# Two-layer latent-attention and retention transformer with Strassen-style feed-forward and gated projection

A Trainium2 kernel in Tile, and a series of changes to it. Each change is traced through the code, then its result is given.

The Python code runs a cost model (Model) and a set of generators (Pipe) while it traces, and the order in which the generators emit instructions is the program order from which all dependencies are drawn. Each layer normalises h, runs attention and retention, adds the output projection, and then runs a feed-forward part of eight blocks whose matrix products use seven sub-products of Strassen type on fp16 high and low halves. load_group and put build the seven weight units on GpSimd, ScalarE and VectorE, while ff1_unit, ff2_unit and gate_unit issue the matmuls and poll the pipe between them. Tag "t" has 12 slots, which room and hold ration, and each PSUM pool has two banks. Flags such as W["t"], sets such as fin and x3done, and the modelled times decide when one generator may issue behind another.

## The inputs

The reference program's inputs, by name, type and shape:

~~~text
x_prompt: float32 [1, 1024, 1024]
x_sample: float32 [1, 32, 1024]
cache_ckv: float32 [2, 1, 256, 256]
cache_krope: float32 [2, 1, 256, 32]
state_ret: float32 [2, 1, 8, 32, 64]
p_prompt: float32 [2, 1, 1024, 256]
p_sample: float32 [2, 1, 32, 256]
norm_mix_w: float32 [2, 1024]
w_in: float32 [2, 1024, 2208]
q_norm_w: float32 [2, 384]
w_uq: float32 [2, 384, 768]
kv_norm_w: float32 [2, 256]
w_ukv: float32 [2, 256, 1024]
ret_gn_w: float32 [2, 512]
w_out: float32 [2, 1024, 1024]
norm_ffn_w: float32 [2, 1024]
w_ff1: float32 [2, 1024, 4096]
w_ff2: float32 [2, 4096, 1024]
norm_ple_w: float32 [2, 1024]
w_ple_gate: float32 [2, 1024, 1024]
w_ple_proj: float32 [2, 256, 1024]
final_norm_w: float32 [1024]
~~~

## The kernel

This version passes the check below. Parts that the changes do not touch are left out, as marked.

~~~python
import heapq
import math
from contextlib import ExitStack
import numpy as np
import concourse.bass as bass
import concourse.tile as tile
from concourse import mybir
from concourse._compat import with_exitstack
from concourse.masks import make_identity
F16 = mybir.dt.float16
F32 = mybir.dt.float32
AF = mybir.ActivationFunctionType
ALU = mybir.AluOpType
AX = mybir.AxisListType
P = 128
D = 1024
SEQ = 1024
DSEQ = 32
PAST = 256
NTOK = SEQ + DSEQ
DEPTH = 2
KT = D // P
QL = 384
KVL = 256
RP = 32
NH = 8
NOPE = 64
DV = 64
RDK = 32
EPS = 1e-6
PLE = 256
DFF = 4096
SA = 32.0
SW = 64.0
UN = 1.0 / (SA * SW)
SQ = 2.0
SK = 8.0
SV = 16.0
SP = math.log(1024.0)
SCALE = (NOPE + RP) ** -0.5
ESC = SCALE / (SQ * SK)
RQ = 4.0
RK = 8.0
RO = RQ * RK * SV
SST = RK * SV
WARM = 44
TILES = [(i * P, P) for i in range(SEQ // P)] + [(SEQ, DSEQ)]
GROUPS = [(0, 384), (384, 384), (768, 288)]
HALF = NTOK // 2
PG = [(i * 176, 176) for i in range(3)]
PW = [(i * 264, 264) for i in range(2)]
PROD = {1: 0, 2: 1, 3: 6, 4: 2, 5: 3, 6: 4, 7: 5}
C_COS, C_SIN, C_DEC, C_G128, C_GIN, C_GP, C_GS, C_MASK, C_N = 0, 288, 576, 592, 594, 596, 598, 600, 728
H_BLK, H_A, H_B, H_N = 0, 512, 640, 704
V_MIX, V_FFN, V_PLE, V_GN, V_L = 0, 8, 16, 24, 28
V_FIN = DEPTH * V_L
V_N = V_FIN + 8
U_Q, U_KV, U_UQ, U_RET, U_UKV, U_OUT, U_FF1, U_FF2, U_GATE, U_PROJ = 0, 8, 16, 22, 46, 50, 66, 130, 194, 210
U_L = 214
class Model:
    COST = {"dve": (0.07, 1 / 960), "act": (0.13, 1 / 1350), "pool": (0.1, 1 / 480)}
    LAG = {"dve": 0.17, "act": 0.16, "pool": 0.08, "pe": 0.24}
    def __init__(self):
        self.free = {"dve": 0.0, "act": 0.0, "pool": 0.0, "pe": 0.0, "dma": 0.0}
        self.write = {}
        self.read = {}
        self.used = {}
        self.pool = {}
    def new(self, tag, bufs, tile):
        ago = self.pool.setdefault(tag, [])
        ts = sorted((self.used.get(n, 0.0) for n in ago), reverse=True)
        if len(ts) >= bufs:
            self.read[tile.name] = {(0, 1 << 30): (ts[bufs - 1], "")}
        ago.append(tile.name)
        del ago[:-4 * bufs]
        return tile
# ... lines 77 to 92 left out
    def late(table, ap, eng):
        d = table.get(ap.name)
        if not d:
            return 0.0
        t = 0.0
        for lo, hi in Model.spans(ap):
            for (a, b), (x, by) in d.items():
                if x > t and by != eng and a <= hi and lo <= b:
                    t = x
        return t
    def ready(self, eng, ins, outs=()):
        t = 0.0
        for ap in ins:
            t = max(t, self.late(self.write, ap, eng))
        for ap in outs:
            t = max(t, self.late(self.write, ap, eng), self.late(self.read, ap, eng))
        return t
    def run(self, eng, ins, outs, cost, lag=None, start=0.0):
        t = max(start, self.free[eng], self.ready(eng, ins, outs))
        self.free[eng] = e = t + cost
        lag = self.LAG[eng] if lag is None else lag
        for table, aps in ((self.read, ins), (self.write, outs)):
            for ap in aps:
                d = table.setdefault(ap.name, {})
                for sp in self.spans(ap):
                    if sp not in d or d[sp][0] <= e + lag:
                        d[sp] = (e + lag, eng)
                self.used[ap.name] = max(e + lag, self.used.get(ap.name, 0.0))
        return e
class Op:
    def __init__(self, engine, name, args, kw, lead=0.3):
        self.engine, self.name, self.args, self.kw, self.lead = engine, name, args, kw, lead
    def when(self):
        ins, outs, _ = self.engine.parts(self.args, self.kw)
        m = self.engine.model
        return max(m.ready(self.engine.kind, ins, outs), m.free[self.engine.kind]) - self.lead
    def emit(self):
        getattr(self.engine, self.name)(*self.args, **self.kw)
class Need:
    def __init__(self, model, *aps, lead=0.0):
        self.model, self.aps, self.lead = model, aps, lead
    def when(self):
        return self.model.ready("pe", self.aps) - self.lead
    def emit(self):
        pass
class Engine:
    def __init__(self, engine, kind, model, keep, ordered):
        self.engine, self.kind, self.model, self.keep, self.ordered = engine, kind, model, keep, ordered
        self.q = Lazy(self)
    @staticmethod
    def parts(args, kw):
        aps = [a for a in args if isinstance(a, bass.AP)]
        out = kw["out"] if "out" in kw else aps.pop(0)
        ins = aps + [a for k, a in kw.items() if k not in ("out", "accum_out") and isinstance(a, bass.AP)]
        outs = [out] + ([kw["accum_out"]] if "accum_out" in kw else [])
        return ins, outs, max(a.free_size() if callable(a.free_size) else a.free_size for a in ins + [out])
    def __getattr__(self, name):
        f = getattr(self.engine, name)
        def emit(*args, **kw):
            ins, outs, n = self.parts([a.ap() if not isinstance(a, bass.AP) and hasattr(a, "mls") else a for a in args], kw)
            c0, c1 = Model.COST[self.kind]
            self.model.run(self.kind, ins, outs, c0 + n * c1)
            x = f(*args, **kw)
            if self.ordered[0]:
                self.keep(x)
            return x
        return emit
class Lazy:
    def __init__(self, engine):
        self.engine = engine
    def __getattr__(self, name):
        return lambda *args, lead=0.3, **kw: Op(self.engine, name, args, kw, lead)
class Pipe:
    def __init__(self):
        self.now = 0.0
        self.n = 0
        self.q = []
    def push(self, t, gen, op):
        heapq.heappush(self.q, (t, self.n, gen, op))
        self.n += 1
    def spawn(self, gen, delay=0.0):
        self.push(self.now + delay, gen, None)
    def _step(self):
        t, _, gen, op = heapq.heappop(self.q)
        self.now = now = max(self.now, t)
        while True:
# ... lines 179 to 192 left out
            if isinstance(op, (int, float)):
                self.push((self.now if self.now > now else max(t, now - 1.5)) + op, gen, None)
                return
    def poll(self):
        while self.q and self.q[0][0] <= self.now:
            self._step()
    def wait(self, done):
        t = self.now
        while not done():
            self._step()
            if self.now - t > 500:
                raise RuntimeError("no progress")
    def drain(self):
        while self.q:
            self._step()
    def later(self, *steps):
        def run():
            for x in steps:
                if callable(x):
                    x()
                else:
                    yield x
        self.spawn(run())
@with_exitstack
def kernel_body(ctx, tc, xT, pT, wts, vecs, qnw, kvnw, cf, ch, cckT, ckrT, st_in,
                       yT, ckv_p, kr_p, st_p, ckv_s, kr_s, st_s):
    nc = tc.nc
    cpool = ctx.enter_context(tc.tile_pool(name="cpool", bufs=1))
    arena = ctx.enter_context(tc.tile_pool(name="arena", bufs=24))
    wpool = ctx.enter_context(tc.tile_pool(name="wpool", bufs=14))
    spool = ctx.enter_context(tc.tile_pool(name="spool", bufs=2))
    tpool = ctx.enter_context(tc.tile_pool(name="tpool", bufs=12))
    ppool = ctx.enter_context(tc.tile_pool(name="ppool", bufs=2))
    mpool = ctx.enter_context(tc.tile_pool(name="mpool", bufs=8))
    ps_mm = ctx.enter_context(tc.tile_pool(name="ps_mm", bufs=2, space=bass.MemoryType.PSUM))
    ps_mx = ctx.enter_context(tc.tile_pool(name="ps_mx", bufs=2, space=bass.MemoryType.PSUM))
    ps_st = ctx.enter_context(tc.tile_pool(name="ps_st", bufs=2, space=bass.MemoryType.PSUM))
    ps_o = ctx.enter_context(tc.tile_pool(name="ps_o", bufs=2, space=bass.MemoryType.PSUM))
    pipe = Pipe()
    model = Model()
    def bank(kind):
        pool = {"mm": ps_mm, "mx": ps_mx, "st": ps_st, "o": ps_o}[kind]
        return model.new(kind, 2, pool.tile([P, 512], F32, tag=kind, name=kind))
    def slot(name):
        return arena.tile([P, 2, NTOK], F16, tag="a", name=name)
    def T(name="t"):
        return model.new("t", 12, tpool.tile([P, HALF], F32, tag="t", name=name))
    live = [0]
    def hold(n):
        live[0] += n
    def room(n):
        return live[0] + n <= 11
    def U2(name="u"):
        u = T(name)
        return u[:, 0:256], u[:, 256:512]
    def PT(name="p"):
        return model.new("t", 12, tpool.tile([P, 2, 512], F16, tag="t", name=name))
    def M(name="m"):
        return mpool.tile([P, 16], F32, tag="m", name=name)
    keep = tc.keep_in_program_order
    ordered = [False]
    dve, act, pool = (Engine(e, k, model, keep, ordered)
                      for e, k in ((nc.vector, "dve"), (nc.scalar, "act"), (nc.gpsimd, "pool")))
    def dma(out, in_):
        model.run("dma", [in_], [out], in_.nbytes() / 180e3 + 0.05, 2.0, pipe.now)
        nc.sync.dma_start(out=out, in_=in_)
    def pe(out, ins, cost):
        pipe.now = model.run("pe", ins, [out], cost)
    def mm(out, lhsT, rhs, start, stop, skip=False):
        keep(nc.tensor.matmul(out, lhsT, rhs, start=start, stop=stop, skip_group_check=skip))
        n = 1
        for d in rhs.shape[1:]:
            n *= d
        pe(out, (lhsT, rhs), max(25.0, (4 if rhs.dtype == F32 else 1) * n / 2.4 + 2.5) / 1000.0)
    def tr(out, in_, ident):
        keep(nc.tensor.transpose(out, in_, ident))
        pe(out, (in_, ident), 0.11)
    h = cpool.tile([P, KT, NTOK], F32, name="h")
    vec = cpool.tile([P, V_N], F32, name="vec")
    c = cpool.tile([P, C_N], F32, name="c")
    c16 = cpool.tile([P, H_N], F16, name="c16")
    wfirst = []
    for g0, gn in [(0, P), (P, P), (2 * P, 384), (640, 416)]:
# ... lines 276 to 279 left out
        if g0 == P:
            for k in range(KT):
                if k % 2 == 0:
                    stage = arena.tile([P, 2, 528], F32, tag="a", name="stage")
# ... lines 284 to 287 left out
    id32 = cpool.tile([P, P], F32, name="id32")
    make_identity(nc, id32)
    id16 = cpool.tile([P, P], F16, name="id16")
    dve.tensor_copy(id16, id32)
    ones = cpool.tile([P, P], F32, name="ones")
    dve.memset(ones, 1.0)
    pw = cpool.tile([P, 8], F32, name="pw")
# ... lines 295 to 301 left out
    def vcol(i):
        return vec[:, i:i + 1]
    def split_a(hi, lo, src, scale):
        act.activation(hi, src, AF.Copy, scale=scale)
        dve.scalar_tensor_tensor(lo, src, scale, hi, op0=ALU.mult, op1=ALU.subtract)
    wcount = [0]
    def load_unit(layer, u, n=512, s=None, w=None):
        if s is None:
            s = spool.tile([P, 512], F32, tag="s", name="s")
            dma(out=s[:, :n], in_=wts[layer, u, :, 0:n])
        if w is None:
            w = wpool.tile([P, 2, 512], F16, tag="w", name="w")
# ... lines 314 to 320 left out
        return w
    def three(ps, pairs, start=True, stop=True, poll=False):
        n = len(pairs)
        for i, (ah, al, bh, bl) in enumerate(pairs):
            mm(ps, ah, bh, start=(start and i == 0), stop=False)
            mm(ps, ah, bl, start=False, stop=False)
            mm(ps, al, bh, start=False, stop=(stop and i == n - 1))
            if poll and i < n - 1:
                pipe.poll()
    def rstd_small(dst, src, n, eps, rows):
        pool.tensor_scalar(src[:rows, :n], src[:rows, :n], eps, None, op0=ALU.add)
        pool.tensor_tensor(dst[:rows, :n], src[:rows, :n], pw[:rows, :n], op=ALU.pow)
    def norm_first(t, xs):
        t0, tn = TILES[t]
        sq = [T("sq0"), T("sq1")]
        sv = [a[:, :512].rearrange("p (k n) -> p k n", k=4)[:, :, :tn] for a in sq]
        for i in range(2):
            act.activation(sv[i], h[:, 4 * i:4 * i + 4, t0:t0 + tn], AF.Square)
        yield
        ps = bank("mx")
# ... lines 341 to 348 left out
        pb = bank("mx")
        mm(pb[:, :tn], ones[:tn, :], diag[:tn, :tn], start=True, stop=True)
        ys = [T("y0"), T("y1")]
        for k in range(KT):
            y = ys[k // 4][:, (k % 4) * P:(k % 4) * P + tn]
            dve.scalar_tensor_tensor(y, h[:, k, t0:t0 + tn], vcol(V_MIX + k), pb[:, :tn],
                                           op0=ALU.mult, op1=ALU.mult)
            hi = xs[k][:, 0, t0:t0 + tn]
            act.activation(hi, y, AF.Copy, scale=1.0)
            pool.tensor_tensor(xs[k][:, 1, t0:t0 + tn], y, hi, op=ALU.subtract)
        yield
    def halves(a):
        return a.rearrange("p (s t) -> p s t", s=2)
    def norm_chain(g, wbase, done, xs=None, ops=None, final=None, fin=None):
        a, w = PG[g]
        n = 2 * w
        yield lambda: room(4)
        hold(4)
        acc = [T("acc0"), T("acc1")]
        left = [2]
        def squares(z):
            ac = acc[z]
            for k in range(z, KT, 2):
                yield lambda: fin is None or k in fin
                hv = halves(h[:, k])[:, :, a:a + w]
                if k < 2:
                    yield act.q.activation(halves(ac[:, :n]), hv, AF.Square)
                else:
                    sq = T("sq")
                    yield act.q.activation(halves(sq[:, :n]), hv, AF.Square)
                    yield dve.q.tensor_tensor(ac[:, :n], ac[:, :n], sq[:, :n], op=ALU.add)
            left[0] -= 1
        for z in range(2):
            pipe.spawn(squares(z))
        yield lambda: left[0] == 0
        hold(-2)
        yield Need(model, acc[0][:, :n], acc[1][:, :n])
        tl = [(o, min(P, n - o)) for o in range(0, n, P)]
        nt = len(tl)
        ps = bank("mx")
        rs = M("rs")
        pool.memset(rs, 1.0)
        for j, (o, tn) in enumerate(tl):
            mm(ps[:tn, j:j + 1], acc[0][:, o:o + tn], ones[:, 0:1], start=True, stop=False)
            mm(ps[:tn, j:j + 1], acc[1][:, o:o + tn], ones[:, 0:1], start=False, stop=True)
        hold(-2)
        lr = tl[-1][1]
        yield dve.q.tensor_scalar(rs[:, :nt - 1], ps[:, :nt - 1], 1.0 / D, EPS, op0=ALU.mult, op1=ALU.add)
        yield dve.q.tensor_scalar(rs[:lr, nt - 1:nt], ps[:lr, nt - 1:nt], 1.0 / D, EPS, op0=ALU.mult, op1=ALU.add)
        yield pool.q.tensor_tensor(rs[:, 4:4 + nt], rs[:, :nt], pw[:, :nt], op=ALU.pow)
        yield lambda: room(2)
        hold(2)
        diag = T("diag")
# ... lines 402 to 412 left out
        rbv = halves(rb[:, :n])
        left = [KT if ops is None else KT // 2]
        def one(k):
            y = T("y")
            yield dve.q.scalar_tensor_tensor(halves(y[:, :n]), hv(k), vcol(wbase + k), rbv, op0=ALU.mult, op1=ALU.mult)
            if final is not None:
                dma(out=halves(final[k * P:(k + 1) * P])[:, :, a:a + w], in_=halves(y[:, :n]))
            else:
                hi, lo = (halves(xs[k][:, i])[:, :, a:a + w] for i in range(2))
                yield act.q.activation(hi, halves(y[:, :n]), AF.Copy, scale=1.0)
                yield (dve if k % 2 else pool).q.tensor_tensor(lo, halves(y[:, :n]), hi, op=ALU.subtract)
            hold(-1)
            left[0] -= 1
        def four(k):
            R1, R2, R3 = T("r1"), T("r2"), T("r3")
            for kk, r in ((k, R1), (k + 4, R2)):
                yield dve.q.scalar_tensor_tensor(halves(r[:, :n]), hv(kk), vcol(wbase + kk), rbv, op0=ALU.mult, op1=ALU.mult)
            y11, y21, s3, y12, y22, s1 = (r[:, i * w:i * w + w] for r in (R1, R2) for i in range(3))
            s2, s4 = R3[:, :w], R3[:, w:2 * w]
            yield dve.q.tensor_tensor(s1, y21, y22, op=ALU.add)
            yield dve.q.tensor_tensor(s3, y11, y21, op=ALU.subtract)
            parts = [4]
            def split(*args):
                yield from split_ops(ops[k], *args)
                parts[0] -= 1
            pipe.spawn(split((0, 5), R1.rearrange("p (o t) -> p o t", o=3)[:, ::2], a, w, pool))
            yield pool.q.tensor_tensor(s2, s1, y11, op=ALU.subtract)
            pipe.spawn(split((3,), s1, a, w, dve))
            yield pool.q.tensor_tensor(s4, y12, s2, op=ALU.subtract)
            pipe.spawn(split((4, 6), halves(R3[:, :n]), a, w, dve))
            pipe.spawn(split((1, 2), halves(R2[:, :n]), a, w, pool))
            yield lambda: parts[0] == 0
            hold(-3)
            left[0] -= 1
        for k in range(left[0]):
            need = 1 if ops is None else 3
            yield lambda: room(need)
            hold(need)
            pipe.spawn(one(k) if ops is None else four(k))
        yield lambda: left[0] == 0
        hold(-1)
        done.add(g)
    def split_ops(op, which, src, a, w, eng):
        if len(which) == 2:
            sl = op["p"][which]
            hi, lo = sl[:, 0, :, a:a + w], sl[:, 1, :, a:a + w]
        else:
            sl = op["o"][which[0]]
            hi, lo = sl[:, 0, a:a + w], sl[:, 1, a:a + w]
        yield act.q.activation(hi, src, AF.Copy, scale=1.0)
        yield eng.q.tensor_tensor(lo, src, hi, op=ALU.subtract)
        for o in which:
            op["n"][o].update(range(a // 88, (a + w) // 88))
    PAIRS_X = ((0, 5), (1, 2), (4, 6), (3,))
    PAIRS_R = ((0, 1), (2, 3), (4, 5), (6,))
    def operands(name, nk, pairs):
        out, single = [], None
        for k in range(nk):
            op = {"p": {}, "o": {}, "n": [set() for _ in range(7)]}
            for pr in pairs:
                if len(pr) == 2 or k % 2 == 0:
                    sl = slot(f"{name}{k}{pr[0]}").rearrange("p a (o t) -> p a o t", o=2)
                if len(pr) == 2:
                    op["p"][pr] = sl
                    op["o"][pr[0]], op["o"][pr[1]] = sl[:, :, 0], sl[:, :, 1]
                else:
                    single = sl if k % 2 == 0 else single
                    op["o"][pr[0]] = single[:, :, k % 2]
            out.append(op)
        return out
    def stage(layer, u):
        b11 = spool.tile([P, 512], F32, tag="s", name="s")
        dma(out=b11, in_=wts[layer, u])
        st2 = arena.tile([P, 2, HALF], F32, tag="a", name="stage")
        dma(out=st2[:, :, :512], in_=wts[layer, u + 2:u + 4].rearrange("u p n -> p u n"))
        b21 = spool.tile([P, 512], F32, tag="s", name="s")
        dma(out=b21, in_=wts[layer, u + 1])
        return b11, b21, st2[:, 0, :512], st2[:, 1, :512]
    wlive = [0]
    def put(W, i, src):
        yield lambda: wlive[0] < 14
        wlive[0] += 1
        w = wpool.tile([P, 2, 512], F16, tag="w", name="w")
        yield act.q.activation(w[:, 0], src, AF.Copy, scale=SW, lead=0.1)
        yield dve.q.scalar_tensor_tensor(w[:, 1], src, SW, w[:, 0], op0=ALU.mult, op1=ALU.subtract, lead=0.1)
        W[i] = w
    def load_group(W, staged, gap, after):
        b11, b21, b12, b22 = staged
        yield lambda: room(2)
        hold(2)
        t1, t2 = T("t1")[:, :512], T("t2")[:, :512]
        def ops():
            yield pool.q.tensor_tensor(t1, b12, b11, op=ALU.subtract)
            yield pool.q.tensor_tensor(t2, b22, t1, op=ALU.subtract)
            W["t"] = True
            yield lambda: 2 in W
            yield pool.q.tensor_tensor(b21, b21, t2, op=ALU.subtract)
            yield pool.q.tensor_tensor(b12, b22, b12, op=ALU.subtract)
            W["b"] = True
        pipe.spawn(ops())
        for i, src in ((1, b11), (2, b21), (5, t1), (6, t2), (3, b22), (7, b12), (4, b21)):
            if i == 5:
                yield lambda: "t" in W
            if i == 7:
                yield lambda: "b" in W
            yield from put(W, i, src)
        hold(-2)
        after()
    def ready(i, W, X, a, w):
        cols = set(range(a // 88, (a + w) // 88))
        return i in W and all(cols <= x["n"][PROD[i]] for x in X)
    def prod(ps, i, W, o, X, a, w, start):
        n = len(X)
        pipe.wait(lambda: ready(i, W, X, a, w))
        for k in range(n):
            wh, wl = (W[i][:, z, o + k * P:o + k * P + P] for z in range(2))
            xh, xl = (X[k]["o"][PROD[i]][:, z, a:a + w] for z in range(2))
            mm(ps[:, :w], wh, xh, start=start and k == 0, stop=False, skip=not start)
            mm(ps[:, :w], wh, xl, start=False, stop=False, skip=not start)
            mm(ps[:, :w], wl, xh, start=False, stop=k == n - 1, skip=not start)
            if k < n - 1:
                pipe.poll()
    tail = [None]
    def flush():
        f, tail[0] = tail[0], None
        if f:
            f()
    def arrive(W, X, a, w):
        if not ready(1, W, X, a, w):
            flush()
        pipe.wait(lambda: ready(1, W, X, a, w))
    acnt = [0]
    def abank():
        acnt[0] += 1
        return bank("o" if acnt[0] % 2 else "st")
    def stt(out, a, s, b, op0=ALU.mult, op1=ALU.add, eng=None):
        (eng or dve).scalar_tensor_tensor(out, a, s, b, op0=op0, op1=op1)
    def unit_c(W, X, a, w, A, t1, c12, c22, c21, f11, fm, f22, f12, f21, free=0):
        E, F = bank("mm"), bank("mx")
        prod(A, 1, W, 0, X, a, w, True)
        act.activation(t1, A[:, :w], AF.Copy, scale=UN)
        pipe.poll()
        flush()
        prod(E, 6, W, 0, X, a, w, True)
        stt(c12, E[:, :w], UN, t1)
        pipe.poll()
        prod(F, 5, W, 0, X, a, w, True)
        stt(c22, F[:, :w], UN, t1)
        pipe.poll()
        prod(A, 2, W, 0, X, a, w, False)
        f11(A)
        fm()
        pipe.poll()
        prod(E, 7, W, 0, X, a, w, False)
        stt(c22, E[:, :w], UN, c22)
        f22()
        pipe.poll()
        prod(F, 3, W, 0, X, a, w, False)
        stt(c12, F[:, :w], UN, c12)
        f12()
        def last():
            prod(E, 4, W, 0, X, a, w, False)
            stt(c21, E[:, :w], UN, t1)
            f21()
            wlive[0] -= free
            pipe.poll()
        tail[0] = last
        pipe.poll()
    def ff1_unit(W, X, a, w, op, free):
        arrive(W, X, a, w)
        pipe.wait(lambda: room(4))
        hold(4)
        R = [T("r1"), T("r2"), T("r3"), T("r4")]
        R1, R2, R3, R4 = R
        def sq(x):
            stt(x, x, 0.0, x, op0=ALU.max, op1=ALU.mult)
        def f11(A):
            act.activation(R1[:, :w], A[:, :w], AF.Relu, scale=UN)
        parts = [4]
        def split(*args):
            yield from split_ops(op, *args)
            parts[0] -= 1
            if parts[0] == 0:
                hold(-4)
        def f22():
            pipe.later(act.q.activation(R2[:, :w], R2[:, :w], AF.Relu), act.q.activation(R2[:, :w], R2[:, :w], AF.Square))
        def f12():
            def rest():
                yield dve.q.scalar_tensor_tensor(R1[:, :2 * w], R1[:, :2 * w], 0.0, R1[:, :2 * w], op0=ALU.max, op1=ALU.mult)
                yield from split((0, 1), halves(R1[:, :2 * w]), a, w, pool)
            pipe.spawn(rest())
        def f21():
            sq(R4[:, w:2 * w])
            def rest():
                yield pool.q.tensor_tensor(R2[:, w:2 * w], R4[:, w:2 * w], R2[:, :w], op=ALU.add)
                pipe.spawn(split((2, 3), halves(R2[:, :2 * w]), a, w, dve))
                yield pool.q.tensor_tensor(R3[:, w:2 * w], R1[:, :w], R4[:, w:2 * w], op=ALU.subtract)
                yield pool.q.tensor_tensor(R3[:, :w], R2[:, w:2 * w], R1[:, :w], op=ALU.subtract)
                pipe.spawn(split((4, 5), halves(R3[:, :2 * w]), a, w, dve))
                yield pool.q.tensor_tensor(R4[:, :w], R1[:, w:2 * w], R3[:, :w], op=ALU.subtract)
                yield from split((6,), R4[:, :w], a, w, dve)
            pipe.spawn(rest())
        unit_c(W, X, a, w, abank(), R3[:, :w], R1[:, w:2 * w], R2[:, :w], R4[:, w:2 * w], f11, lambda: None, f22, f12, f21, free)
    def ff2_unit(W, X, a, w, m0):
        acnt[0] += 1
        kind = "o" if acnt[0] % 2 else "st"
        A = [bank(kind) for _ in range(2)]
        E = [bank("mm") for _ in range(2)]
        hq = lambda r, n, hf: h[:, m0 + r + 2 * n, hf * HALF + a:hf * HALF + a + w]
        sc = 1.0 / SW
        def add(r, n, hf, ps):
            stt(hq(r, n, hf), ps[:, :w], sc, hq(r, n, hf))
        def side(r, n, hf, ps, t):
            act.activation(t, ps[:, :w], AF.Copy, scale=sc)
            def finish():
                yield pool.q.tensor_tensor(hq(r, n, hf), hq(r, n, hf), t, op=ALU.add)
                if r == 1:
                    hold(-1)
            pipe.spawn(finish())
        for i in (1, 7, 2, 6, 4, 3, 5):
            if i in (2, 3):
                pipe.wait(lambda: room(1))
                hold(1)
                t = T("t")
            for r in range(2):
                ps = A[r] if i in (1, 6, 5) else E[r] if i in (7, 4) else bank("mx")
                prod(ps, i, W, 2 * r * P, X, a, w, i in (1, 7, 2, 3))
                if i == 1:
                    add(r, 0, 0, ps)
                elif i == 7:
                    add(r, 1, 1, ps)
                elif i == 2:
                    side(r, 0, 0, ps, t[:, r * w:r * w + w])
                elif i == 6 or i == 4:
                    add(r, 0, 1, ps)
                elif i == 3:
                    side(r, 1, 0, ps, t[:, r * w:r * w + w])
                else:
                    add(r, 1, 0, ps)
                    add(r, 1, 1, ps)
                pipe.poll()
            if i == 1:
                flush()
    def need(done, g):
        pipe.wait(lambda: g in done)
    def fm_group(ps, wsl, xs, g, nk, order=None):
        g0, gn = GROUPS[g]
        three(ps[:, :gn], [wsl(k) + (xs[k][:, 0, g0:g0 + gn], xs[k][:, 1, g0:g0 + gn])
                           for k in (order or range(nk))])
    def wfm(units):
        def f(k):
            w = units[k // 4]
            o = (k % 4) * P
            return w[:, 0, o:o + P], w[:, 1, o:o + P]
        return f
    rot = [0]
    def any_bank():
        rot[0] = (rot[0] + 1) % 4
        return bank(("mm", "mx", "st", "o")[rot[0]])
    kr_c = cpool.tile([P, 2, PAST], F16, name="kr_c")
    sbar = cpool.tile([P, 2, 64], F32, name="sbar")
    sb16 = cpool.tile([P, 2, 2, 64], F16, name="sb16")
    ck_c = cpool.tile([P, 2, 2, PAST], F16, name="ck_c")
    xs = [slot(f"x{k}") for k in range(KT)]
    xdone = set()
    nf = [norm_first(t, xs) for t in range(len(TILES))]
    warm = bank("mm")
    wsrc = cpool.tile([P, P], F16, name="wsrc")
    dve.memset(wsrc, 0.0)
    for _ in range(WARM):
        mm(warm[:, 0:P], wsrc, wsrc, start=True, stop=True)
    for t in (0, 0, 0, 1, 1):
        next(nf[t])
    for L in range(DEPTH):
        vb = L * V_L
        nwt = arena.tile([P, 2, QL], F32, tag="a", name="nwt")
        nwt, nwt_ = nwt[:, 0], nwt[:, 1, :KVL]
# ... lines 690 to 773 left out
        s = spool.tile([P, 512], F32, tag="s", name="s")
        dma(out=s.rearrange("p (k t) -> p k t", k=2), in_=cckT[L].rearrange("(k p) t -> p k t", p=P))
        split_a(ck_c[:, 0], ck_c[:, 1], s.rearrange("p (k t) -> p k t", k=2), SA)
        s = spool.tile([P, 512], F32, tag="s", name="s")
# ... lines 778 to 782 left out
        Q = [[slot(f"q{p}{i}") for i in range(2)] for p in range(4)]
# ... lines 784 to 813 left out
        def ret_step(hf, t, t0, tn, ps, wvg, mrh, L=L, vb=vb):
# ... lines 815 to 827 left out
            kt = ppool.tile([P, 2, 128], F16, tag="kt", name="kt", bufs=3)
            dve.tensor_copy(kt[:tn, 0], qk[:tn, 128:256])
            dve.tensor_tensor(kt[:tn, 1], qk[:tn, 128:256], kt[:tn, 0], op=ALU.subtract)
            vt = ppool.tile([P, 2, 256], F16, tag="vt", name="vt", bufs=2)
# ... lines 832 to 836 left out
            fq = ppool.tile([P, 2, 2, 128], F16, tag="fq", name="fq", bufs=2)
# ... lines 838 to 879 left out
            if t >= 7:
                so = ppool.tile([P, 64], F32, tag="so", name="so")
# ... lines 882 to 915 left out
        def first(gen):
            d, v = next(gen)
            def rest():
                yield d
                yield from gen
            r = rest()
            next(r)
            return d, v, r
# ... lines 924 to 943 left out
        def kv_proj(p, st, L=L, ck=ck, krn=krn):
# ... lines 945 to 948 left out
            VK = [slot(f"v{p}{i}") for i in range(2)]
# ... lines 950 to 984 left out
        def max_pass(p, i, st, Q=Q):
# ... lines 986 to 1005 left out
            m16 = ppool.tile([P, 16], F16, tag="m16", name="m16", bufs=2)
# ... lines 1007 to 1075 left out
        def o_chain(p, j, o):
            if ma[p] is None:
                ma[p] = slot(f"ma{p}")
            q0 = j * 256
            pt = bank("mm")
            for qq in range(2):
                tr(pt[:, qq * P:(qq + 1) * P], o[:, qq * P:(qq + 1) * P], id32)
            split_a(ma[p][:, 0, q0:q0 + 256], ma[p][:, 1, q0:q0 + 256], pt[:, 0:256], SA / SV)
            yield 0.0
# ... lines 1085 to 1132 left out
        def chunk(gen):
            next(gen, None)
            pipe.poll()
        def run_all(gen):
            for _ in gen:
                pipe.poll()
        def out_part(ps, w, src, m, g):
            g0, gn = GROUPS[g]
            fm_group(ps, lambda k: (w[:, 0, k * P:(k + 1) * P], w[:, 1, k * P:(k + 1) * P]), src, g, 4)
            hh = h[:, m, g0:g0 + gn]
            dve.scalar_tensor_tensor(hh, ps[:, :gn], UN, hh, op0=ALU.mult, op1=ALU.add)
        def out_ret(L=L):
            un = {}
            for g, m in [(0, m) for m in range(8)] + [(g, m) for m in range(8) for g in (1, 2)]:
                if m not in un:
                    un[m] = load_unit(L, U_OUT + 2 * m + 1)
                out_part(bank("mm"), un[m], mr, m, g)
                yield
# ... lines 1151 to 1189 left out
        W = [{} for _ in us]
# ... lines 1191 to 1194 left out
        while pend:
            pv_tile(*pend.pop(0))
            pipe.poll()
        run_all(fill)
        pipe.drain()
        ordered[0] = True
        x2 = operands("x2", KT // 2, PAIRS_X)
        x2done = set()
        wlive[0] = 6
        def load(n, gap=2.1, delay=0.0):
            def after():
                if n + 1 < len(us):
                    staged[n + 1] = stage(L, us[n + 1])
            if n < len(us):
                def wait():
                    yield delay
                    yield lambda: n in staged
                    yield from load_group(W[n], staged[n], gap, after)
                pipe.spawn(wait())
        for g, (a, w) in enumerate(PG):
            if g == 0:
                load(0, 1.6)
            if g == 2:
                load(1, 1.6)
            fin = set()
            pipe.spawn(norm_chain(g, vb + V_FFN, x2done, ops=x2, fin=fin))
            for m in range(KT):
                ps = any_bank()
                three(halves(ps[:, :2 * w]), [tuple(un[m][:, i, k * P:(k + 1) * P] for i in range(2)) +
                                              tuple(halves(ma[k][:, i])[:, :, a:a + w] for i in range(2)) for k in range(4)])
                hh = halves(h[:, m])[:, :, a:a + w]
                stt(hh, halves(ps[:, :2 * w]), UN, hh)
                fin.add(m)
                if g == 2 and m < 6:
                    wlive[0] -= 1
                pipe.poll()
        def load_gate(wg, L=L):
            def fetch(u):
                t = spool.tile([P, 512], F32, tag="s", name="s")
                dma(out=t, in_=wts[L, u])
                return t
            seq = []
            for m in range(KT):
                if m % 2 == 0:
                    seq.append((m, "p", U_PROJ + m // 2))
                seq += [(m, i, U_GATE + 2 * m + i) for i in range(2)]
            nxt = [fetch(u) for _, _, u in seq[:2]]
            yield 2.5
            for n, (m, i, u) in enumerate(seq):
                src = nxt.pop(0)
                if i == "p":
                    while not room(1) or (m > 2 and m - 4 not in pjdone):
                        yield 0.3
                    hold(1)
                    w = PT("up")
                    act.activation(w[:, 0], src, AF.Copy, scale=SW)
                    yield 0.7
                    stt(w[:, 1], src, SW, w[:, 0], op1=ALU.subtract)
                    wg[m]["p"] = wg[m + 1]["p"] = w
                    yield 0.7
                else:
                    yield from put(wg[m], i, src)
                if n + 2 < len(seq):
                    nxt.append(fetch(seq[n + 2][2]))
        pjdone = set()
        def gate_unit(wm, x3, pp, m, g):
            a, w = PG[g]
            n = 2 * w
            pipe.wait(lambda: all(i in wm for i in ("p", 0, 1)))
            pj, ps = any_bank(), any_bank()
            xv = lambda x, i: halves(x[:, i])[:, :, a:a + w]
            three(halves(pj[:, :n]), [tuple(wm["p"][:, i, (2 * k + m % 2) * P:(2 * k + m % 2 + 1) * P] for i in range(2)) +
                                      tuple(xv(pp[k], i) for i in range(2)) for k in range(2)])
            t = T("pj")
            act.activation(t[:, :n], pj[:, :n], AF.Copy, scale=0.5 * UN)
            if g == 2 and m % 2:
                hold(-1)
                pjdone.add(m - 1)
            pipe.poll()
            three(halves(ps[:, :n]), [tuple(wm[k // 4][:, i, (k % 4) * P:(k % 4 + 1) * P] for i in range(2)) +
                                      tuple(xv(x3[k], i) for i in range(2)) for k in range(KT)], poll=True)
            th = T("th")
            act.activation(th[:, :n], ps[:, :n], AF.Tanh, scale=0.5 * UN)
            hold(2)
            def fin():
                yield dve.q.scalar_tensor_tensor(t[:, :n], th[:, :n], 1.0, t[:, :n], op0=ALU.add, op1=ALU.mult)
                hh = halves(h[:, m])[:, :, a:a + w]
                yield (pool if m % 2 else dve).q.tensor_tensor(hh, halves(t[:, :n]), hh, op=ALU.add)
                hold(-2)
                hdone[g].add(m)
            pipe.spawn(fin())
        x3done = set()
        for e in range(8):
            rr = operands("r", 2, PAIRS_R)
            if e == 0:
                load(2, 1.8)
                for g, z in [(0, 0), (1, 0), (0, 1), (1, 1), (2, 0), (2, 1)]:
                    ff1_unit(W[z], x2, *PG[g], rr[z], 7 if g == 2 else 0)
            else:
                for z in range(2):
                    load(4 * e + z + 1)
                    for a, w in PW:
                        ff1_unit(W[4 * e + z], x2, a, w, rr[z], 7 if a else 0)
            if e == 4:
                pp = [slot(f"pp{k}") for k in range(2)]
                def load_pp(pp=pp, L=L):
                    for k in range(2):
                        for g0, gn in GROUPS:
                            while not room(1):
                                yield 0.3
                            hold(1)
# ... lines 1306 to 1308 left out
                            hi, lo = (pp[k][:, i, g0:g0 + gn] for i in range(2))
                            act.activation(hi, s[:, :gn], AF.Copy, scale=SA)
                            yield 0.6
                            stt(lo, s[:, :gn], SA, hi, op1=ALU.subtract)
                            hold(-1)
                pipe.spawn(load_pp())
            if e == 7:
                x3 = [slot(f"x3{k}") for k in range(KT)]
            for z in range(2):
                n = 4 * e + 2 + z
                load(n + 1)
                if n == 31:
                    wg = [{} for _ in range(KT)]
                    pipe.spawn(load_gate(wg))
                for g, (a, w) in enumerate(PW if e < 7 else PG):
                    ff2_unit(W[n], rr, a, w, 4 * z)
                    if n == 31:
                        pipe.spawn(norm_chain(g, vb + V_PLE, x3done, xs=x3), 0.8)
                    pipe.poll()
                wlive[0] -= 7
        final = L == DEPTH - 1
        hdone = [set() for _ in PG]
        for mb in range(2):
            if mb == 1 and not final:
                xs = [slot(f"x{k}") for k in range(KT)]
                xdone = set()
            for g, (a, w) in enumerate(PG):
                if mb == 1:
                    if final:
                        pipe.spawn(norm_chain(g, V_FIN, set(), final=yT, fin=hdone[g]))
                    else:
                        pipe.spawn(norm_chain(g, (L + 1) * V_L + V_MIX, xdone, xs=xs, fin=hdone[g]))
                for m in range(4 * mb, 4 * mb + 4):
                    need(x3done, g)
                    gate_unit(wg[m], x3, pp, m, g)
                    if g == 2:
                        wlive[0] -= 2
                    pipe.poll()
        ordered[0] = False
    pipe.drain()
_INS = ["xT", "pT", "wts", "vecs", "qnw", "kvnw", "cf", "ch", "cckT", "ckrT", "st_in"]
_OUTS = [((D, NTOK), "float32"), ((DEPTH, SEQ, KVL), "float32"), ((DEPTH, SEQ, RP), "float32"),
# ... lines 1351 to 1380 left out
def _units(i):
    f = np.float32
    L = DEPTH
# ... lines 1384 to 1397 left out
    def fm(a):
        K, N = a.shape[1:]
        return a.reshape(L, K // 512, 4, P, N // P, P).transpose(0, 4, 1, 3, 2, 5).reshape(L, -1, P, 512)
# ... lines 1401 to 1428 left out
def kernel(**inputs):
# ... lines 1430 to 1434 left out
    for name in _INS:
        a = lay[name]
        arrays[f"in_{name}_dram"] = a
        args.append(nc.dram_tensor(f"in_{name}_dram", a.shape, mybir.dt.from_np(a.dtype), kind="ExternalInput").ap())
    for i, (shape, dtype) in enumerate(_OUTS):
        args.append(nc.dram_tensor(f"out_{i}_dram", shape, mybir.dt.from_np(np.dtype(dtype)), kind="ExternalOutput").ap())
# ... lines 1441 to 1448 left out
~~~

## The check

Each version is built for the chip and then run in the instruction-level simulator with its race detector on. The run must end, and the outputs must be finite and agree with the reference within bounds. A version can fail by a data race (a PSUM bank conflict among them), a semaphore race, a deadlock, NaN or inf, wrong values, a read of memory that it has not written, or a refusal by the build. The simulator fills memory that was never written with NaN and refuses most reads of bytes that still belong to an earlier tile. Tile gives a tile its slot at its first write; tiles of one tag take their slots in the order in which the code first writes them, while other ready work may be reordered; a deadlock over slots is found when the kernel is built.

## Change 1, to the kernel above

This one passes the check and is taken as given; a later change starts from it.

~~~diff
--- before.py
+++ after.py
@@ -504,18 +504,16 @@
         def ops():
             yield pool.q.tensor_tensor(t1, b12, b11, op=ALU.subtract)
             yield pool.q.tensor_tensor(t2, b22, t1, op=ALU.subtract)
-            W["t"] = True
             yield lambda: 2 in W
             yield pool.q.tensor_tensor(b21, b21, t2, op=ALU.subtract)
             yield pool.q.tensor_tensor(b12, b22, b12, op=ALU.subtract)
-            W["b"] = True
+            W["t"] = True
         pipe.spawn(ops())
         for i, src in ((1, b11), (2, b21), (5, t1), (6, t2), (3, b22), (7, b12), (4, b21)):
-            if i == 5:
+            if i in (7, 4):
                 yield lambda: "t" in W
-            if i == 7:
-                yield lambda: "b" in W
             yield from put(W, i, src)
+            yield 0.6
         hold(-2)
         after()
     def ready(i, W, X, a, w):
~~~

## Change 2, on top of change 1

This one passes the check and is taken as given; a later change starts from it.

~~~diff
--- before.py
+++ after.py
@@ -513,7 +513,7 @@
             if i in (7, 4):
                 yield lambda: "t" in W
             yield from put(W, i, src)
-            yield 0.6
+            yield 0.0
         hold(-2)
         after()
     def ready(i, W, X, a, w):
~~~

## Change 3, to the kernel above

This one passes the check and is taken as given; some later changes start from it.

~~~diff
--- before.py
+++ after.py
@@ -241,7 +241,7 @@
     def hold(n):
         live[0] += n
     def room(n):
-        return live[0] + n <= 11
+        return live[0] + n <= 12
     def U2(name="u"):
         u = T(name)
         return u[:, 0:256], u[:, 256:512]
@@ -359,9 +359,12 @@
         yield
     def halves(a):
         return a.rearrange("p (s t) -> p s t", s=2)
+    turn = [0, 0]
     def norm_chain(g, wbase, done, xs=None, ops=None, final=None, fin=None):
         a, w = PG[g]
         n = 2 * w
+        before = turn[1]
+        turn[1] += 1
         yield lambda: room(4)
         hold(4)
         acc = [T("acc0"), T("acc1")]
@@ -444,11 +447,13 @@
             yield lambda: parts[0] == 0
             hold(-3)
             left[0] -= 1
+        yield lambda: turn[0] >= before
         for k in range(left[0]):
             need = 1 if ops is None else 3
             yield lambda: room(need)
             hold(need)
             pipe.spawn(one(k) if ops is None else four(k))
+        turn[0] += 1
         yield lambda: left[0] == 0
         hold(-1)
         done.add(g)
@@ -493,8 +498,8 @@
         yield lambda: wlive[0] < 14
         wlive[0] += 1
         w = wpool.tile([P, 2, 512], F16, tag="w", name="w")
-        yield act.q.activation(w[:, 0], src, AF.Copy, scale=SW, lead=0.1)
-        yield dve.q.scalar_tensor_tensor(w[:, 1], src, SW, w[:, 0], op0=ALU.mult, op1=ALU.subtract, lead=0.1)
+        yield act.q.activation(w[:, 0], src, AF.Copy, scale=SW, lead=0.8)
+        yield dve.q.scalar_tensor_tensor(w[:, 1], src, SW, w[:, 0], op0=ALU.mult, op1=ALU.subtract, lead=0.8)
         W[i] = w
     def load_group(W, staged, gap, after):
         b11, b21, b12, b22 = staged
@@ -589,21 +594,25 @@
         def f11(A):
             act.activation(R1[:, :w], A[:, :w], AF.Relu, scale=UN)
         parts = [4]
+        there = []
         def split(*args):
             yield from split_ops(op, *args)
             parts[0] -= 1
             if parts[0] == 0:
                 hold(-4)
         def f22():
-            pipe.later(act.q.activation(R2[:, :w], R2[:, :w], AF.Relu), act.q.activation(R2[:, :w], R2[:, :w], AF.Square))
+            pipe.later(act.q.activation(R2[:, :w], R2[:, :w], AF.Relu), act.q.activation(R2[:, :w], R2[:, :w], AF.Square),
+                       lambda: there.append(22))
         def f12():
             def rest():
                 yield dve.q.scalar_tensor_tensor(R1[:, :2 * w], R1[:, :2 * w], 0.0, R1[:, :2 * w], op0=ALU.max, op1=ALU.mult)
+                there.append(12)
                 yield from split((0, 1), halves(R1[:, :2 * w]), a, w, pool)
             pipe.spawn(rest())
         def f21():
             sq(R4[:, w:2 * w])
             def rest():
+                yield lambda: len(there) == 2
                 yield pool.q.tensor_tensor(R2[:, w:2 * w], R4[:, w:2 * w], R2[:, :w], op=ALU.add)
                 pipe.spawn(split((2, 3), halves(R2[:, :2 * w]), a, w, dve))
                 yield pool.q.tensor_tensor(R3[:, w:2 * w], R1[:, :w], R4[:, w:2 * w], op=ALU.subtract)
@@ -613,7 +622,12 @@
                 yield from split((6,), R4[:, :w], a, w, dve)
             pipe.spawn(rest())
         unit_c(W, X, a, w, abank(), R3[:, :w], R1[:, w:2 * w], R2[:, :w], R4[:, w:2 * w], f11, lambda: None, f22, f12, f21, free)
-    def ff2_unit(W, X, a, w, m0):
+    def ff2_unit(W, X, a, w, m0, fin=None):
+        left = [3]
+        def part():
+            left[0] -= 1
+            if fin is not None and left[0] == 0:
+                fin.update(range(m0, m0 + 4))
         acnt[0] += 1
         kind = "o" if acnt[0] % 2 else "st"
         A = [bank(kind) for _ in range(2)]
@@ -628,6 +642,7 @@
                 yield pool.q.tensor_tensor(hq(r, n, hf), hq(r, n, hf), t, op=ALU.add)
                 if r == 1:
                     hold(-1)
+                    part()
             pipe.spawn(finish())
         for i in (1, 7, 2, 6, 4, 3, 5):
             if i in (2, 3):
@@ -653,6 +668,7 @@
                 pipe.poll()
             if i == 1:
                 flush()
+        part()
     def need(done, g):
         pipe.wait(lambda: g in done)
     def fm_group(ps, wsl, xs, g, nk, order=None):
@@ -1221,7 +1237,7 @@
             for m in range(KT):
                 ps = any_bank()
                 three(halves(ps[:, :2 * w]), [tuple(un[m][:, i, k * P:(k + 1) * P] for i in range(2)) +
-                                              tuple(halves(ma[k][:, i])[:, :, a:a + w] for i in range(2)) for k in range(4)])
+                                              tuple(halves(ma[k][:, i])[:, :, a:a + w] for i in range(2)) for k in range(4)], poll=True)
                 hh = halves(h[:, m])[:, :, a:a + w]
                 stt(hh, halves(ps[:, :2 * w]), UN, hh)
                 fin.add(m)
@@ -1284,6 +1300,7 @@
                 hdone[g].add(m)
             pipe.spawn(fin())
         x3done = set()
+        x3fin = [set() for _ in PG]
         for e in range(8):
             rr = operands("r", 2, PAIRS_R)
             if e == 0:
@@ -1321,9 +1338,9 @@
                     wg = [{} for _ in range(KT)]
                     pipe.spawn(load_gate(wg))
                 for g, (a, w) in enumerate(PW if e < 7 else PG):
-                    ff2_unit(W[n], rr, a, w, 4 * z)
                     if n == 31:
-                        pipe.spawn(norm_chain(g, vb + V_PLE, x3done, xs=x3), 0.8)
+                        pipe.spawn(norm_chain(g, vb + V_PLE, x3done, xs=x3, fin=x3fin[g]))
+                    ff2_unit(W[n], rr, a, w, 4 * z, x3fin[g] if e == 7 else None)
                     pipe.poll()
                 wlive[0] -= 7
         final = L == DEPTH - 1
~~~

## Change 4, on top of change 3

~~~diff
--- before.py
+++ after.py
@@ -363,8 +363,6 @@
     def norm_chain(g, wbase, done, xs=None, ops=None, final=None, fin=None):
         a, w = PG[g]
         n = 2 * w
-        before = turn[1]
-        turn[1] += 1
         yield lambda: room(4)
         hold(4)
         acc = [T("acc0"), T("acc1")]
@@ -447,13 +445,11 @@
             yield lambda: parts[0] == 0
             hold(-3)
             left[0] -= 1
-        yield lambda: turn[0] >= before
         for k in range(left[0]):
             need = 1 if ops is None else 3
             yield lambda: room(need)
             hold(need)
             pipe.spawn(one(k) if ops is None else four(k))
-        turn[0] += 1
         yield lambda: left[0] == 0
         hold(-1)
         done.add(g)
~~~

The turn counter and its wait are removed, so norm_chain generators no longer start their one or four steps in ticket order. Two things are to be checked: whether every wait on room can still be met when several chains spawn these steps together, and whether an "mx" bank requested by norm_chain never depends on a ps whose accumulation is still open in three.

A chain reaches `yield lambda: room(need)` after `hold(-2)` has run twice for acc and sq, so while it waits it keeps only rb, counted 1. one keeps 1 and four keeps 3; both wait only for their own engine instructions and then give back. In the ff1 part the standing count is 4 for the previous unit's R tiles, 2 for load_group and 3 for three rb tiles. That is 9, and four's 3 makes 12, which room allows. Finished chains return rb, and ff1_unit's 4 then fits: 4 + 2 + 4 = 10. In ff2_unit a chain in squares keeps 4, two rb 2, two "up" tiles 2 and t 1, so room(1) reaches 10. In the gate part that sum lacks t, and gate_unit's 2 go back in its fin without a wait on room.

ps_mx has two bufs, and one three is open at a time. The deleted wait stood below `rbv`, and one and four call no bank. Chains reach `ps = bank("mx")` only when their group's fin is full, and the fins fill one group apart. The other buffer's readers need only matmuls issued earlier, and the Trainium skill's TensorE page says matmuls complete in program order. No open ps is waited on.

Verdict: it passes the check.

Result: the version passed the check.

## Change 5, on top of change 3

~~~diff
--- before.py
+++ after.py
@@ -447,13 +447,11 @@
             yield lambda: parts[0] == 0
             hold(-3)
             left[0] -= 1
-        yield lambda: turn[0] >= before
         for k in range(left[0]):
             need = 1 if ops is None else 3
             yield lambda: room(need)
             hold(need)
             pipe.spawn(one(k) if ops is None else four(k))
-        turn[0] += 1
         yield lambda: left[0] == 0
         hold(-1)
         done.add(g)
~~~

The wait on turn[0] and its increment are deleted from norm_chain, while before and turn[1] are still assigned. Two things are to be checked: whether a bank("mx") taken by norm_chain during a polled three never waits on the ps still being accumulated, and whether the room waits of all chains can be met when their one or four steps interleave freely.

`ps = bank("mx")` in norm_chain is followed by its matmuls without a yield, and then by `dve.q.tensor_scalar` reads of ps. ps_mx has two bufs; the three that is being polled keeps at most one, since only one is open at a time. The other belongs to a tile whose matmuls are already issued, and the Trainium skill's TensorE page has matmuls complete in program order, so its readers need nothing behind the request. A chain gets there only when its own group's fin is full, and the fins fill a group apart. one and four, which the deleted wait held back, call no bank.

A chain that waits at `room(need)` has run `hold(-2)` twice and keeps rb alone, 1. Beside ff1 the standing holders are 4 for R, 2 for load_group and 3 for three rb tiles: 9, and four's 3 gives 12, the limit. Each four returns 3 and each finished chain 1, after which ff1_unit's request stands at 4 + 2 + 4 = 10. Beside ff2_unit a chain in squares keeps 4, two rb 2, two "up" tiles 2 and t 1, so the room(1) of a one step reaches 10. No wait reads before or turn[1], so interleaved steps all drain.

Verdict: it passes the check.

Result: the version passed the check.

## Change 6, on top of change 2

~~~diff
--- before.py
+++ after.py
@@ -504,6 +504,7 @@
         def ops():
             yield pool.q.tensor_tensor(t1, b12, b11, op=ALU.subtract)
             yield pool.q.tensor_tensor(t2, b22, t1, op=ALU.subtract)
+            W["t"] = True
             yield lambda: 2 in W
             yield pool.q.tensor_tensor(b21, b21, t2, op=ALU.subtract)
             yield pool.q.tensor_tensor(b12, b22, b12, op=ALU.subtract)
~~~

An additional W["t"] = True is set in ops() directly after t2 is computed, while the pause after each put stays 0.0. Two things are to be checked: whether the updates of b12 and b21 are issued before put reads them for units 7 and 4, and whether t1 and t2 are written before put reads them for units 5 and 6.

ops() overwrites b12 in its fourth Pool instruction, after `yield lambda: 2 in W`. put reads b12 for unit 7 behind `if i in (7, 4)`, whose only condition is `"t" in W`. The new `W["t"] = True` stands before the wait on unit 2, so that condition is true once t2 is issued, and no line puts the fourth subtraction ahead of put.

Only the Model's times remain. With pauses of 0.0, units 5, 6 and 3 take 0.60 us each, so unit 7 is read 1.81 us after unit 2. ops() waits 0.1 + 0.60 + 0.17 us for VectorE's read of b21, then spends 1.17 us on the third subtraction; with its 0.3 lead the fourth issues at 1.74. One Pool instruction from rest() in ff1_unit, 0.47 us at 176 columns, exceeds that margin of 0.07.

t1 and t2 are the first two writes of ops() and lie two puts ahead of their reads; the diff leaves them alone. Unit 7 is built from the unsubtracted b12, the later write becomes a mere overwrite, and the feed-forward products are wrong.

Verdict: it gives wrong values.

Result: the version gave wrong values.

~~~text
output 0 (1, 1024, 1024): relative error 5.855e-01 (under 2e-2 is asked for); farthest at (0, 686, 367): 0.7695792317390442 for -3.6861047744750977
output 1 (1, 32, 1024): relative error 8.238e-01 (under 2e-2 is asked for); farthest at (0, 1, 74): -1.7444677352905273 for 1.7826144695281982
output 2 (2, 1, 1024, 256): relative error 3.336e-01 (under 2e-2 is asked for); farthest at (1, 0, 672, 14): 1.7089935541152954 for -2.1218345165252686
output 3 (2, 1, 1024, 32): relative error 3.288e-01 (under 2e-2 is asked for); farthest at (1, 0, 940, 0): 3.4879908561706543 for 0.7043759822845459
output 4 (2, 1, 8, 32, 64): relative error 5.684e-01 (under 2e-2 is asked for); farthest at (1, 0, 4, 27, 58): 24.237895965576172 for -5.76867151260376
[cut]
~~~
